# A change to a kernel

A Trainium2 kernel in raw Bass. Each change is traced through the code before it is run; then its result is given, and at the end why.

## The inputs

From the reference program:

~~~python
D_MODEL = 1024
BATCH = 1
SEQ = 256
DEPTH = 2
GRID_W = 64
CTX_LEN = 256
N_MIXERS = 3
N_MOD = 9
FFN_HIDDEN = 256 * ((8 * D_MODEL + 767) // 768)
FFN_RESIDUAL = 0.5
DN_HEAD_DIM = 128
DN_HEADS = D_MODEL // DN_HEAD_DIM
DN_CONV = 5
DN_CHUNK = 64
SWA_HEAD_DIM = 64
SWA_HEADS = D_MODEL // SWA_HEAD_DIM
SWA_KV_HEADS = SWA_HEADS // 4
WINDOW = 128
ATTN_BLOCK = 128
RET_HEADS = 4
RET_QK_DIM = D_MODEL // RET_HEADS
RET_V_DIM = 2 * RET_QK_DIM
RET_CHUNK = 128
ROPE_BASE = 10000.0
EPS = 1e-6
DEPTH_2 = 1
MEM_LEN = 256
NEG_INF = -1e30
CONV_DIM = D_MODEL
CONV_KERNEL = 31
SSD_INNER = 2 * D_MODEL
SSD_HEAD_DIM = 64
SSD_HEADS = SSD_INNER // SSD_HEAD_DIM
SSD_GROUPS = 4
SSD_STATE = 128
SSD_CONV = 4
SSD_CHUNK = 128
SSD_XBC = SSD_INNER + 2 * SSD_GROUPS * SSD_STATE
ATTN_HEADS = 16
ATTN_KV_HEADS = 4
ATTN_HEAD_DIM = 64
ATTN_DIM = ATTN_HEADS * ATTN_HEAD_DIM
ATTN_KV_DIM = ATTN_KV_HEADS * ATTN_HEAD_DIM
ATTN_WINDOW = 128
REL_BUCKETS = 32
REL_MAX_DIST = 128
XATTN_HEADS = 4
def setup_inputs(seed=0):
    out = dict(first_inputs(seed))
    for name, value in second_inputs(seed + 1).items():
        if name != "x":
            out[name + "_2"] = value
    return out
def setup_inputs(seed=0):
    import zlib
    import numpy as np
    out = dict(_drawn_inputs(seed))
    spreads = {}
    factors = {'norm_g': 5.744,
     'dn_o_gain': 8.0,
     'swa_q_gain': 8.0,
     'swa_k_gain': 8.0,
     'swa_sink': 8.0,
     'rel_table_2': 28.777,
     'norm_mix_2': 4.604,
     'gate_bias_2': 31.88,
     'conv_dw_b_2': 31.827,
     'conv_ln_g_2': 39.525,
     'conv_ln_b_2': 184.73,
     'ssd_conv_b_2': 32.759,
     'ssd_D_2': 200.0,
     'ssd_norm_g_2': 30.564,
     'attn_q_norm_2': 8.0,
     'attn_k_norm_2': 8.0,
     'attn_sinks_2': 200.0,
     'norm_xattn_2': 8.0,
     'norm_mem_2': 8.0,
     'xattn_q_norm_2': 8.0,
     'xattn_k_norm_2': 8.0,
     'norm_mlp_2': 14.176}
    for name, (base, spread) in spreads.items():
        noise = np.random.default_rng([zlib.crc32(name.encode()), seed]).standard_normal(out[name].shape)
        drawn = base * np.exp(spread * noise) if base else spread * noise
        out[name] = __import__('jax').numpy.asarray(drawn.astype(out[name].dtype))
    for name, factor in factors.items():
        out[name] = (out[name] * factor).astype(out[name].dtype)
    return out
~~~

## The kernel

This version passes the check below. Parts that the changes do not touch are left out, as marked.

~~~python
from contextlib import ExitStack
import concourse.bass as bass
from concourse import mybir
F32 = mybir.dt.float32
F32R = mybir.dt.float32r
ACT = mybir.ActivationFunctionType
ALU = mybir.AluOpType
AX_X = mybir.AxisListType.X
P = 128
D = 1024
KT = D // P
CTX, LAT = 256, 256
TOK = CTX + LAT
# ... lines 14 to 17 left out
UNIT = 8
LANDS, SLOTS = 3, 4
# ... lines 20 to 26 stand in the diff
class Progress:
    def __init__(self, sem, steps, counted):
        self.sem, self.steps, self.counted, self.count = sem, steps, counted, 0
    def mark(self, *names):
        self.count += 1
        for name in names:
            assert self.steps.setdefault(name, self.count) == self.count, f"two steps are called {name}"
        return self.sem, 1
    def after(self, *name):
        if name not in self.steps:
            assert not self.counted, f"nothing makes {name}"
            return self.sem, 1
        return self.sem, self.steps[name]
# ... lines 40 to 70 left out
class Kit:
# ... lines 72 to 74 left out
        self.PE, self.AC, self.DV, self.PO = (
            Progress(sem(name), steps.setdefault(name, {}), counted)
            for name in ("pe_done", "act_done", "dve_done", "pool_done"))
# ... lines 78 to 86 left out
        self.B = [ctx.enter_context(nc.psum_tensor(f"bank{b}", [P, BANK], F32)) for b in range(8)]
        self.C = {}
# ... lines 89 to 107 left out
    def places(self):
        at = self.at
# ... lines 110 to 117 left out
        self.pieces = f("ada_pieces", 132, 256)
        self.qkv, self.z, self.convs = f("dn_qkv", 32, 24, TOK), f("dn_z", 80, KT, TOK), f("dn_convs", 96, 4, TOK)
# ... lines 120 to 131 stand in the diff
        self.q1, self.k1, self.v1 = f("swa_q", 32, KT, LAT), f("swa_k", 40, 2, TOK), f("swa_v", 44, 4, 256)
        self.o1_hi, self.o1_lo = r("swa_o_hi", 48, KT, LAT), r("swa_o_lo", 56, KT, LAT)
# ... lines 134 to 162 left out
def feed_act(k, act, limit):
    F = k.F
    while F.hi_made < limit:
# ... lines 166 to 169 left out
        k.nc.scalar.activation(k.WH[:, u % SLOTS, :], k.W[:, u % LANDS, :], ACT.Copy).then_inc(*k.AC.mark(("unit hi", u)))
        F.hi_made += 1
def feed_pool(k, pool, limit):
    F = k.F
    while F.lo_made < limit:
        u = F.lo_made
        pool.wait_ge(*k.AC.after("unit hi", u))
        k.nc.gpsimd.tensor_tensor(k.WL[:, u % SLOTS, :], k.W[:, u % LANDS, :], k.WH[:, u % SLOTS, :].bitcast(F32),
                                  ALU.subtract).then_inc(*k.PO.mark(("unit lo", u)))
# ... lines 179 to 184 left out
def tile_parts(k, pe, stream, tile, width=P):
    per = 1024 // width
    u, at = k.F.base[stream] + tile // per, tile % per * width
    if at == 0:
        pe.wait_ge(*k.PO.after("unit lo", u))
    return k.WH[:, u % SLOTS, at:at + width], k.WL[:, u % SLOTS, at:at + width]
def linear(k, pe, st, stream, n_tiles, depth, x, tokens, freed, ready=None, first=1, beside=None):
    nc = k.nc
    def one(n, d):
        t = d * first + n if n < first else n * depth + d
        w = tile_parts(k, pe, stream, t)
        mm = three(nc, k.B[n % 4][:, 0:tokens], w, x(d), d == 0, d == depth - 1)
        names = []
        if t % UNIT == UNIT - 1:
            names.append(("unit used", k.F.unit(stream, t)))
        if d == depth - 1:
            names.append((st, "acc", n))
        if names:
            mm.then_inc(*k.PE.mark(*names))
# ... lines 204 to 225 left out
    slot, before = ada_slot(u)
# ... lines 227 to 229 left out
    slot, before = ada_slot(u)
# ... lines 231 to 247 left out
        mm = nc.tensor.matmul(k.B[7][:, 8 * m:8 * m + 8], k.pieces[:, m * P:(m + 1) * P], k.C["sel"], start=True, stop=True)
# ... lines 249 to 261 left out
    at = slice(4 * u - 12, 4 * u + 4)
# ... lines 263 to 295 left out
def stat_pe(k, pe, st, d, tokens, bank=4):
    pe.wait_ge(*k.AC.after(st, "sq", d))
    for c in range(tokens // P):
        mm = k.nc.tensor.matmul(k.B[bank][:, c:c + 1], k.sq[:, d % 2, c * P:(c + 1) * P], k.C["ones"][:, 0:1],
                                start=d == 0 and c == 0, stop=d == KT - 1, skip_group_check=True)
# ... lines 301 to 308 left out
def sums_act(k, act, st, d, src, ready):
# ... lines 310 to 313 left out
    to = k.sq[:, d % 2, 0:tokens] if d else k.sqs[:, 0:tokens]
# ... lines 315 to 321 left out
def rms_act(k, act, st, tokens, bank=4):
# ... lines 323 to 325 left out
def spread_pe(k, pe, st, tokens, bank=5):
    pe.wait_ge(*k.DV.after(st, "r"))
    for c in range(tokens // P):
        mm = k.nc.tensor.transpose(k.B[bank][:, c * P:(c + 1) * P], k.rr[:, c:c + 1].to_broadcast([P, P]), k.C["ident"])
# ... lines 330 to 342 left out
def norm_x_dve(k, dve, st, d, src, work, tokens, bank=5):
# ... lines 344 to 351 left out
def norm_dve(k, dve, st, src, work, tokens, parts, bank=5):
# ... lines 353 to 416 left out
    def after(n):
        if beside is not None:
            beside(n)
# ... lines 420 to 446 left out
QKV, DN_TILES = 24, 33
flat = lambda t: t.rearrange("p a b -> p (a b)")
ck = lambda t, c: t[:, c * P:(c + 1) * P]
# ... lines 450 to 472 left out
                mm = nc.tensor.transpose(k.B[5][:, c * 32:(c + 1) * 32], k.abt[0:32, c * P:(c + 1) * P], k.C["ident"][0:32, 0:32])
# ... lines 474 to 490 left out
                    mm = nc.tensor.transpose(ck(k.B[bank], c), column(k.rr, m * 4 + c).to_broadcast([P, P]), k.C["ident"])
# ... lines 492 to 494 left out
def delta_act(k, act):
    nc, st = k.nc, "dn"
    B, dg, tmp = k.B, k.dg, k.ab_tmp
    ab = B[5][:, 0:128].rearrange("p (x w h) -> p x w h", w=2, h=8)
    for n in range(DN_TILES):
# ... lines 500 to 503 left out
        elif n <= QKV:
            m = n - 1
            act.wait_ge(*k.DV.after(st, "conv", m))
            nc.scalar.activation(k.qkv[:, m, :], k.convs[:, m % 4, :], ACT.Silu).then_inc(*k.AC.mark((st, "qkv", m)))
            if m < 16:
                act.wait_ge(*k.AC.after(st, "qkv", m))
                if m >= 2:
                    act.wait_ge(*k.PE.after(st, "stat", m - 2))
                nc.scalar.activation(k.sq[:, m % 2, :], k.qkv[:, m, :], ACT.Square).then_inc(*k.AC.mark((st, "sq", m)))
            if m == 1:
                act.wait_ge(*k.DV.after(st, "|x|"))
                nc.scalar.activation(dg["beta"][:].rearrange("p (x h) -> p x h", h=8), ab[:, :, 1, :],
                                     ACT.Sigmoid).then_inc(*k.AC.mark((st, "beta")))
# ... lines 517 to 520 left out
            if m == 5:
                act.wait_ge(*k.DV.after(st, "to end"))
                nc.scalar.activation(dg["eg_neg"][:], B[5][:, 128:192], ACT.Exp).then_inc(*k.AC.mark((st, "eg")))
                nc.scalar.activation(dg["ea"][:], B[5][:, 192:256], ACT.Exp).then_inc(*k.AC.mark((st, "ea")))
                nc.scalar.activation(dg["ekd"][:], dg["ekd"][:], ACT.Exp).then_inc(*k.AC.mark((st, "ekd")))
# ... lines 526 to 528 left out
        else:
            m = n - 1 - QKV
            act.wait_ge(*k.PE.after(st, "acc", n))
# ... lines 532 to 550 left out
def delta_dve(k, dve):
    nc, st = k.nc, "dn"
    B, dg, tmp, C = k.B, k.dg, k.ab_tmp, k.C
    ab = B[5][:, 0:128].rearrange("p (x w h) -> p x w h", w=2, h=8)
    eights = lambda t: t.rearrange("p (x h) -> p x h", h=8)
    for n in range(1, DN_TILES):
        m = n - 1
        if m < QKV:
            dve.wait_ge(*k.PE.after(st, "acc", n))
# ... lines 560 to 566 left out
        if m == 2:
# ... lines 568 to 570 left out
            nc.vector.scalar_tensor_tensor(dg["g"][:], tmp[:, 3], -1.0, C["dn_a_log"], ALU.mult, ALU.mult).then_inc(*k.DV.mark((st, "g")))
        if m == 5:
            dve.wait_ge(*k.PE.after(st, "sums"))
            nc.vector.tensor_copy(dg["gc"][:], B[5][:, 128:192]).then_inc(*k.DV.mark((st, "gc")))
            dve.wait_ge(*k.DV.after(st, "gc"))
            nc.vector.tensor_tensor(dg["ekd"][:], B[5][:, 192:256], dg["gc"][:], ALU.subtract).then_inc(*k.DV.mark((st, "to end")))
        if m == 6:
            dve.wait_ge(*k.AC.after(st, "ekd"))
            nc.vector.tensor_scalar(dg["eg_neg"][:], dg["eg_neg"][:], -1.0, None, ALU.mult).then_inc(*k.DV.mark((st, "-eg")))
# ... lines 580 to 583 left out
        if m >= QKV:
            for j in (m - QKV, m - QKV + 8):
                dve.wait_ge(*k.PE.after(st, "spread", j))
                nc.vector.scalar_tensor_tensor(k.qkv[:, j, :], k.qkv[:, j, :], P ** -0.5 if j < 8 else 1.0, B[5 + j // 8][:],
                                               ALU.mult, ALU.mult).then_inc(*k.DV.mark((st, "normed", j)))
def four(k, bank, lhs, rhs, name):
    for c in range(CHUNKS):
        mm = k.nc.tensor.matmul(ck(bank, c), lhs[:, c, :], rhs[:, c, :], start=True, stop=True)
    mm.then_inc(*k.PE.mark(name))
# ... lines 593 to 601 stand in the diff
        mm = k.nc.tensor.transpose(ck(bank, c), src(c), k.C["ident"])
    mm.then_inc(*k.PE.mark(name))
def ktok(k, i):
    return k.qkv[:, 16 + i, :].rearrange("p (c n) -> p c n", c=CHUNKS)
def head_kv_pe(k, pe, i):
    if i == 0:
        pe.wait_ge(*k.DV.after("dn", "normed", 15))
    else:
        pe.wait_ge(*k.AC.after("head", i - 2, "wt", 1) if i >= 2 else k.DV.after("head", 0, "qkt", 1))
# ... lines 611 to 617 left out
def head_kq_pe(k, pe, i):
    kh, qh = k.qkv[:, 8 + i, :], k.qkv[:, i, :]
    for bank, rhs, name, d in ((k.B[6], kh, "kk", 0), (k.B[7], qh, "kq", 1)):
        pe.wait_ge(*k.AC.after("head", i, "egb", d))
        pe.wait_ge(*k.DV.after("head", i, "dd", d, 3))
# ... lines 623 to 640 stand in the diff
    pe.wait_ge(*k.AC.after("head", i, "ys", d))
    if i + 1 < DN_HEADS:
        pe.wait_ge(*k.DV.after("head", i + 1, "qkt", 1))
    four(k, k.B[6 + d], ktok(k, i), k.ps[d], ("head", i, "wT", d))
def head_vn_pe(k, pe, i, t, d):
    c = ORDER[d][t]
    if t:
        pe.wait_ge(*k.AC.after("head", i, "wt", d))
        pe.wait_ge(*k.DV.after("head", i, "state", t - 1, d))
        k.nc.tensor.matmul(ck(k.B[2 + d], c), k.wt[d][:, c, :], k.S[d][:], start=False, stop=True,
                           skip_group_check=True).then_inc(*k.PE.mark(("head", i, "vn", t, d)))
def head_o_pe(k, pe, i, t, d):
    nc, c, p = k.nc, ORDER[d][t], i % 3
    if t == 0 and d == 0 and i:
# ... lines 655 to 660 stand in the diff
                     skip_group_check=True).then_inc(*k.PE.mark(("head", i, "o", t, d)))
    if t < CHUNKS - 1:
        pe.wait_ge(*k.AC.after("head", i, "vnd", t, d))
        nc.tensor.matmul(ck(k.B[5], d), ktok(k, i)[:, c, :], k.vnd[d][:], start=True,
                         stop=True).then_inc(*k.PE.mark(("head", i, "ds", t, d)))
def head_stat_pe(k, pe, i):
    pe.wait_ge(*k.AC.after("head", i, "sq_o"))
    for c in range(CHUNKS):
        mm = k.nc.tensor.matmul(k.B[5][:, 256 + c:257 + c], ck(k.osq, c), k.C["ones"][:, 0:1], start=True, stop=True)
    mm.then_inc(*k.PE.mark(("head", i, "stat")))
def heads_pe(k, pe):
# ... lines 672 to 690 stand in the diff
            if i and s <= CHUNKS:
# ... lines 692 to 751 stand in the diff
    def tokens(i):
# ... lines 753 to 755 left out
        nc.scalar.activation(w4(k.vtok[i % 2]), B[6][:], ACT.Copy).then_inc(*k.AC.mark(("head", i, "vtok")))
        act.wait_ge(*k.PE.after("head", i, "kT"))
        nc.scalar.activation(k.qkv[:, 16 + i, :], B[7][:], ACT.Copy).then_inc(*k.AC.mark(("head", i, "ktok")))
    def growth(i, d):
        act.wait_ge(*k.PE.after("head", i, "gcb", d))
        if i >= 3:
            act.wait_ge(*k.PE.after("head", i - 3, "o", 3, d))
        nc.scalar.activation(w4(k.qg[i % 3][d]), B[6 + d][:], ACT.Exp).then_inc(*k.AC.mark(("head", i, "egb", d)))
# ... lines 764 to 779 stand in the diff
        at = slice(4 * (i + 1 - n), 4 * (i + 1))
        nc.scalar.activation(k.rms[:, at], k.ostat[:, at], ACT.Sqrt, scale=1.0 / P, bias=k.C["eps"]).then_inc(*k.AC.mark(("head", i, "rms")))
    tokens(0)
    for d in range(2):
# ... lines 784 to 803 stand in the diff
                    if i >= 2:
                        act.wait_ge(*k.PE.after("head", i - 2, "vn", 3, d))
                    nc.scalar.activation(w4(k.wt[d]), B[6 + d][:], ACT.Copy).then_inc(*k.AC.mark(("head", i - 1, "wt", d)))
            if i and s < CHUNKS:
                for d in range(2):
# ... lines 809 to 814 left out
                    nc.scalar.activation(k.vnd[d][:], k.vnew[d][:], ACT.Identity,
                                         scale=column(dg["ekd"], (d * 4 + c) * 8 + i - 1)).then_inc(*k.AC.mark(("head", i - 1, "vnd", s - 1, d)))
            if i and s == 5:
                act.wait_ge(*k.PE.after("head", i - 1, "o", 3, 1))
# ... lines 819 to 835 stand in the diff
    for i in range(DN_HEADS):
        act.wait_ge(*k.DV.after("head", i, "out"))
        nc.scalar.activation(k.o_hi[:, i, :], k.z[:, i, :], ACT.Copy).then_inc(*k.AC.mark(("head", i, "o hi")))
def heads_dve(k, dve):
    nc, B, dg, C = k.nc, k.B, k.dg, k.C
    w4 = lambda t: flat(t[:])
    per_chunk = lambda t, c, d, i: column(t, (c * 2 + d) * 8 + i)
    def differences(i, d):
        dve.wait_ge(*k.AC.after("head", i, "egb", d))
        if i >= 3:
            dve.wait_ge(*k.PE.after("head", i - 3, "o", 3, d))
        for c in range(CHUNKS):
            nc.vector.scalar_tensor_tensor(k.qkt[i % 3][d][:, c, :], ck(B[6 + d], c), column(dg["gc"], (d * 4 + c) * 8 + i),
                                           C["behind"][:, d, :], ALU.subtract, ALU.add).then_inc(*k.DV.mark(("head", i, "dd", d, c)))
# ... lines 850 to 876 stand in the diff
                    dve.wait_ge(*k.PE.after("head", i - 1, "vn", s - 1, d) if s > 1 else k.PE.after("head", i - 1, "u", d))
                    if s > 1:
                        dve.wait_ge(*k.PE.after("head", i - 1, "ds", s - 2, d))
# ... lines 880 to 891 stand in the diff
                    dve.wait_ge(*k.PE.after("head", i - 1, "ds", s - 1, 1))
                    if s > 1:
                        dve.wait_ge(*k.DV.after("head", i - 1, "state", s - 2, d))
                        ins = nc.vector.scalar_tensor_tensor(k.S[d][:], k.S[d][:], column(dg["ea"], (d * 4 + c) * 8 + i - 1),
                                                             ck(B[5], d), ALU.mult, ALU.add)
# ... lines 897 to 909 stand in the diff
                nc.vector.scalar_tensor_tensor(z, B[4][:], C["dn_o_gain"], z, ALU.mult, ALU.mult).then_inc(*k.DV.mark(("head", i - 1, "gated")))
        if i:
            dve.wait_ge(*k.PE.after("head", i - 1, "stat"))
            nc.vector.tensor_copy(k.ostat[:, 4 * i - 4:4 * i], B[5][:, 256:260]).then_inc(*k.DV.mark(("head", i - 1, "ostat")))
# ... lines 914 to 920 left out
def heads_end_dve(k, dve):
    nc = k.nc
    for half in range(2):
        at = slice(16 * half, 16 * half + 16)
        dve.wait_ge(*k.AC.after("head", 4 * half + 3, "rms"))
        nc.vector.reciprocal(k.rr[:, at], k.rms[:, at]).then_inc(*k.DV.mark(("head", 4 * half + 3, "r")))
    for i in range(DN_HEADS):
        z = k.z[:, i, :]
        dve.wait_ge(*k.PE.after("head", i, "spread"))
        nc.vector.tensor_tensor(z, z, k.B[4 + i % 4][:], ALU.mult).then_inc(*k.DV.mark(("head", i, "out")))
def heads_end_pool(k, pool):
    for i in range(DN_HEADS):
        pool.wait_ge(*k.AC.after("head", i, "o hi"))
        k.nc.gpsimd.tensor_tensor(k.o_lo[:, i, :], k.z[:, i, :], k.o_hi[:, i, :].bitcast(F32),
                                  ALU.subtract).then_inc(*k.PO.mark(("head", i, "o lo")))
# ... lines 936 to 941 left out
        self.n_tokens, self.first, self.blocks = n_tokens, first, blocks
# ... lines 943 to 949 left out
        mm = k.nc.tensor.matmul(k.B[bank][:, at + 2 * c:at + 2 * c + 2], k.sq[:, n % 2, c * P:(c + 1) * P], sel,
                                start=True, stop=True)
    mm.then_inc(*k.PE.mark((st, name + " stat", n)))
def small_spread_pe(k, pe, st, name, n, chunks, bank, col, to):
# ... lines 954 to 957 left out
            mm = k.nc.tensor.matmul(half(k.B[bank], hh)[:, to + c * P:to + (c + 1) * P], r, k.C["ident"], start=True, stop=True)
    mm.then_inc(*k.PE.mark((st, name + " spread", n)))
# ... lines 960 to 1063 left out
    nc, st, C = k.nc, w.st, k.C
# ... lines 1065 to 1102 left out
def window_heads_pe(k, pe, w):
    nc, st = k.nc, w.st
    q_done = "q roped" if w.rope else "q normed"
    def turned(n, x):
        a, b, kt = keys_of(w, x)
        pe.wait_ge(*k.DV.after(st, "p", n, x))
        if x >= 2 or n:
            pe.wait_ge(*k.AC.after(st, "pt", *((n, x - 2) if x >= 2 else (n - 1, x + 2))))
        for t in range(kt):
            mm = nc.tensor.transpose(k.B[4 + x % 2][:, blk(t)], w.sc[:, n % 2, x, blk(t)], k.C["ident"])
        mm.then_inc(*k.PE.mark((st, "pT", n, x)))
# ... lines 1114 to 1116 left out
        at = (2 * (n // 4) + hh) * HEAD
# ... lines 1118 to 1139 left out
def window_heads_act(k, act, w):
    nc, st = k.nc, w.st
    mx, nm, sums, es, tot, rt, sk = ([w.cols[:, p, m, :] for p in range(2)] for m in range(7))
# ... lines 1143 to 1163 left out
def window_heads_dve(k, dve, w, mask, fill=lambda n: None):
    nc, st = k.nc, w.st
    mx, nm, sums, es, tot, rt, sk = ([w.cols[:, p, m, :] for p in range(2)] for m in range(7))
# ... lines 1167 to 1218 left out
    for at in range(KT):
# ... lines 1220 to 1302 left out
        mm = three(k.nc, k.B[2][:, 0:LAT], tile_parts(k, pe, stream, t), (hi[:, d, :], lo[:, d, :]), d == 0, d == KT - 1)
    mm.then_inc(*k.PE.mark(("unit used", k.F.unit(stream, t)), (st, "acc", n)))
def beside_dve(k, dve, j):
    bank = k.B[2][:, 0:LAT]
# ... lines 1307 to 1334 left out
                mm = nc.tensor.transpose(k.B[5][:, blk(c)], k.rr[:, 8 + c:9 + c].to_broadcast([P, P]), k.C["ident"])
# ... lines 1336 to 1342 left out
                mm = nc.tensor.transpose(k.B[6][:, blk(c)], k.rr[:, 10 + c:11 + c].to_broadcast([P, P]), k.C["ident"])
# ... lines 1344 to 1350 left out
        mm = nc.tensor.transpose(k.B[1][:, t * 32:(t + 1) * 32], k.dtt[0:32, t * P:(t + 1) * P], k.C["ident"][0:32, 0:32])
# ... lines 1352 to 1407 left out
        mm = nc.tensor.transpose(k.B[4][:, g * P:(g + 1) * P], state_in(g)[:, 0:P], k.C["ident"])
# ... lines 1409 to 1453 left out
            mm = nc.tensor.transpose(k.B[3 + j % 2][:, blk(c)], k.xbc[:, j, blk(c)], k.C["ident"])
# ... lines 1455 to 1506 left out
def ssd_heads_act(k, act):
# ... lines 1508 to 1522 left out
    def decay(j):
        act.wait_ge(*k.DV.after("ssd", "dd", j, 3))
        nc.scalar.activation(flat(k.dec2[:, j % 3]), flat(k.dec2[:, j % 3]), ACT.Exp).then_inc(*k.AC.mark(("ssd", "dec", j)))
# ... lines 1526 to 1555 left out
def ssd_heads_dve(k, dve):
    nc, sg, C = k.nc, k.sg, k.C
# ... lines 1558 to 1599 left out
    pairs = t[:, 32:48].rearrange("p (g j c) -> p g j c", j=2, c=2)
# ... lines 1601 to 1622 left out
            mm = nc.tensor.transpose(k.B[4 + g][:, blk(c)], k.rr[:, 2 * g + c:2 * g + c + 1].to_broadcast([P, P]), k.C["ident"])
        if g == 0:
            for c in range(2):
                mm = nc.tensor.transpose(k.B[4][:, blk(2 + c)], k.rr[:, 8 + c:9 + c].to_broadcast([P, P]), k.C["ident"])
# ... lines 1627 to 1644 left out
    nc, C = k.nc, k.C
# ... lines 1646 to 1716 left out
    at = (0 if st == "cross k" else 8) + n // 2 * 2
# ... lines 1718 to 1721 left out
        mm = k.nc.tensor.matmul(k.B[7][:, at + c:at + c + 1], k.xsq[:, n % 2, blk(c)], k.C["ones"][:, 0:1],
                                start=n == 0 and c == 0, stop=n % 2 == 1, skip_group_check=True)
    mm.then_inc(*k.PE.mark((st, "stat", n)))
def cross_spread_pe(k, pe, st):
    at = 0 if st == "cross k" else 8
# ... lines 1727 to 1742 left out
    at = 0 if st == "cross k" else 8
# ... lines 1744 to 1766 left out
    at = 0 if st == "cross k" else 8
# ... lines 1768 to 1776 left out
def cross_heads_pe(k, pe):
# ... lines 1778 to 1786 left out
    def turned(x):
        pe.wait_ge(*k.DV.after("cross", "p", x))
        if x >= 2:
            pe.wait_ge(*k.AC.after("cross", "pt", x - 2))
        for t in range(2):
            mm = nc.tensor.transpose(k.B[4 + x % 2][:, blk(t)], k.xsc[:, x % 4, blk(t)], k.C["ident"])
        mm.then_inc(*k.PE.mark(("cross", "pT", x)))
# ... lines 1794 to 1812 left out
def cross_heads_act(k, act):
    nc = k.nc
    mx, nm, sums, rt = (k.xcols[:, n, :] for n in range(4))
# ... lines 1816 to 1834 left out
def cross_heads_dve(k, dve):
    nc = k.nc
    mx, nm, sums, rt = (k.xcols[:, n, :] for n in range(4))
# ... lines 1838 to 1908 left out
    norm, up, down, l, n, tokens, after, units = MLPS[st]
# ... lines 1910 to 1914 left out
    norm, up, down, l, n, tokens, after, units = MLPS[st]
# ... lines 1916 to 1918 left out
    norm, up, down, l, n, tokens, after, units = MLPS[st]
# ... lines 1920 to 1923 left out
    norm, up, down, l, n, tokens, after, units = MLPS[st]
# ... lines 1925 to 2093 left out
def pool_program(k, pool):
    norm = lambda st, where: norm_pool(k, pool, st, *where[1:])
    first, lat, second = first_norm(k, TOK), first_norm(k, LAT), second_norm(k)
# ... lines 2097 to 2129 left out
def sp_program(k, sp, out):
# ... lines 2131 to 2135 left out
    def level():
        sp.wait_ge(*k.DV.after("ada mod", ADA_DELTA[-1]))
        sp.dma_start(k.level[:], dram["late_level"]).then_inc(k.level_landed, 16)
# ... lines 2139 to 2146 left out
    def mem():
        sp.wait_ge(*k.PE.after("attn out", "acc", KT - 1))
        sp.dma_start(k.mem[:], dram["late_mem"]).then_inc(k.mem_landed, 16)
    skew = k.nc.dram_tensor(f"skew{int(k.counted)}", [P, 16, 384], F32, kind="Internal").ap()
    late = {F.base["w_dn"] + 27: level, F.base["w_down10"] + 10: rope, F.base["w_swa_q"]: rel,
# ... lines 2152 to 2212 left out
def rows(a, *shape):
    import numpy as np
    return np.broadcast_to(a.reshape(shape), (P, *shape))
def shape_constants(c, t):
    import numpy as np
    f = np.float32
    j, i = np.arange(P)[:, None], np.arange(P)[None, :]
# ... lines 2220 to 2229 stand in the diff
    c["sel"] = (np.arange(P)[:, None] // 32 * 2 + np.arange(P)[:, None] % 32 - np.where(np.arange(P)[:, None] % 32 < 2, 0, 99) == np.arange(8)[None, :]).astype(f)
    c["sel64"] = (np.arange(P)[:, None] // HEAD == np.arange(2)[None, :]).astype(f)
    c["until"] = np.stack([a.astype(f) for a in ahead], 1)
# ... lines 2233 to 2239 stand in the diff
    c["rot"] = rot
    n = np.arange(LAT)
    inv = (f(10000.0) ** (-np.arange(16, dtype=f) / f(16))).astype(f)
    ang = np.concatenate([(n // 64).astype(f)[:, None] * inv, (n % 64).astype(f)[:, None] * inv], 1)
    t["late_rope"] = np.stack([np.tile(fn(ang).astype(f).T, (4, 1)) for fn in (np.cos, np.sin)], 1)
# ... lines 2245 to 2253 left out
def layout_first(I, c, t):
    import numpy as np
    two = lambda a: np.stack([a, a], -1)
# ... lines 2257 to 2262 left out
    dn = I["dn_w_in"][0]
# ... lines 2264 to 2280 left out
def layout_second(I, c, t):
    import numpy as np
    I = {n[:-2]: (a if n in ("mem_2", "rel_table_2") else a[0]) for n, a in I.items() if n.endswith("_2")}
# ... lines 2284 to 2328 left out
~~~

## The check

Each version is built for the chip and then run in the instruction-level simulator with its race detector on. The run must end, and the outputs must be finite and agree with the reference within bounds. A version can fail by a data race, a semaphore race, a deadlock, NaN or inf, wrong values, a read of memory that it has not written, or a refusal by the build. The simulator fills memory that was never written with NaN and refuses most reads of bytes that still belong to an earlier tile.

## Change 1, to the kernel above

~~~diff
--- before.py
+++ after.py
@@ -20,7 +20,8 @@
 KB = 1024
 ADA_FIRST = 8
 CHUNKS = TOK // P
-LEVELS = 7
+BLK, SMALL = 32, 5
+LAST = 6
 DN_HEADS = D // P
 ORDER = ((0, 1, 2, 3), (1, 0, 3, 2))
 INNER, GROUPS = 16, 4
@@ -120,12 +121,17 @@
         self.abt, self.ab_tmp = f("dn_abt", 104, TOK), f("dn_ab_tmp", 106, 4, 64)
         self.dg = {n: f("dn_" + n, 133 + .25 * m, 64) for m, n in enumerate(("g", "beta", "gc", "eg_neg", "ekd", "ea"))}
         self.o_hi, self.o_lo = r("dn_o_hi", 32, KT, TOK), r("dn_o_lo", 48, KT, TOK)
-        self.level = f("dn_level", 126, 2 * LEVELS, P)
+        self.level = f("dn_level", 126, 2 * SMALL + 1, BLK)
         two = lambda name, kb: [[f(f"dn_{name}{p}{d}", kb + 4 * p + 2 * d, CHUNKS, P) for d in range(2)] for p in range(2)]
         one = lambda name, kb: [f(f"dn_{name}{d}", kb + 2 * d, CHUNKS, P) for d in range(2)]
-        self.qkt, self.qg, self.lm, self.Y = two("qkt", 0) + [one("qkt2", 20)], two("qg", 8) + [one("qg2", 100)], one("lm", 16), two("y", 24)
+        small = lambda name, kb: [[f(f"dn_{name}{p}{d}", kb + p + .5 * d, CHUNKS, BLK) for d in range(2)] for p in range(2)]
+        self.qkt, self.qg, self.Y = two("qkt", 0) + [one("qkt2", 20)], two("qg", 8) + [one("qg2", 100)], one("y", 24)
+        self.lm = [f(f"dn_lm{d}", 16 + 2 * d, SMALL, CHUNKS, BLK) for d in range(2)]
+        self.yb, self.xb, self.ad = small("yb", 28), small("xb", 30), [f(f"dn_ad{d}", 134.5 + .5 * d, CHUNKS, BLK) for d in range(2)]
+        self.xt, self.pb = f("dn_xt", 127.5, CHUNKS, 64), [f(f"dn_pb{d}", 128.5 + .5 * d, CHUNKS, BLK) for d in range(2)]
+        self.p6 = f("dn_p6", 129.5, CHUNKS, 64)
         self.vtok = [f(f"dn_vtok{p}", 96 + 2 * p, CHUNKS, P) for p in range(2)]
-        self.at_, self.XT, self.ps, self.wt = one("at", 104), one("xt", 108), one("ps", 112), one("wt", 116)
+        self.at_, self.ps, self.wt = two("at", 104), one("ps", 112), one("wt", 116)
         self.vnew, self.vnd, self.S = ([f(f"dn_{n}{d}", 120 + m + .5 * d, P) for d in range(2)] for m, n in enumerate(("vnew", "vnd", "state")))
         self.osq, self.ostat = f("dn_osq", 124, TOK), f("dn_ostat", 123, 32)
         self.rope, self.window = f("rope", 124, 2, LAT), f("window", 126, 2, TOK)
@@ -593,9 +599,19 @@
 def quadrant(d):
     halves = slice(0, 64), slice(64, P)
     return halves[d], halves[1 - d]
-def four_last(k, bank, to, lhs, rhs, at, name):
+def block(b):
+    return slice(b * BLK, (b + 1) * BLK)
+def pairs(d):
+    return ((0, 1), (2, 3)) if d == 0 else ((1, 0), (3, 2))
+def blocks(k, bank, at, which, lhs, rhs, name):
     for c in range(CHUNKS):
-        mm = k.nc.tensor.matmul(bank[to, c * P + at:c * P + at + 64], lhs(c), rhs(c), start=True, stop=True)
+        for rows, to in which:
+            mm = k.nc.tensor.matmul(bank[block(to), at + c * BLK:at + (c + 1) * BLK], lhs(rows, to, c), rhs(rows, to, c), start=True, stop=True)
+    mm.then_inc(*k.PE.mark(name))
+EACH = [(b, b) for b in range(P // BLK)]
+def four_last(k, bank, to, lhs, rhs, name):
+    for c in range(CHUNKS):
+        mm = k.nc.tensor.matmul(bank[to, c * 64:c * 64 + 64], lhs(c), rhs(c), start=True, stop=True)
     mm.then_inc(*k.PE.mark(name))
 def turns(k, bank, src, name):
     for c in range(CHUNKS):
@@ -623,18 +639,42 @@
         for c in range(CHUNKS):
             mm = k.nc.tensor.matmul(ck(bank, c), ck(kh, c), ck(rhs, c), start=True, stop=True)
         mm.then_inc(*k.PE.mark(("head", i, name)))
-def head_first_turn_pe(k, pe, i, d):
-    pe.wait_ge(*k.PO.after("head", i, "y0", d))
-    if i:
-        pe.wait_ge(*k.DV.after("head", i - 1, "y", LEVELS - 1, d))
-    turns(k, k.B[d], lambda c: k.Y[i % 2][d][:, c, :], ("head", i, "yT", 0, d))
+def head_p_pe(k, pe, i, s, d):
+    p = i % 2
+    pe.wait_ge(*k.DV.after("head", i, "x", s - 1, d))
+    if s < SMALL:
+        pe.wait_ge(*k.PO.after("head", i, "lm", s, d))
+        if s == 1 and i:
+            pe.wait_ge(*k.DV.after("head", i - 1, "y", LAST, d))
+        blocks(k, k.B[d], 0, EACH, lambda r, q, c: k.lm[d][block(r), s - 1, c, :], lambda r, q, c: k.xb[p][d][block(r), c, :], ("head", i, "p", s, d))
+    elif s == SMALL:
+        blocks(k, k.B[d], 0, pairs(d), lambda r, q, c: k.at_[p][d][block(r), c, block(q)], lambda r, q, c: k.xb[p][d][block(r), c, :],
+               ("head", i, "p", s, d))
+    else:
+        r, q = quadrant(d)
+        pe.wait_ge(*k.PO.after("head", i, "xt", d))
+        four_last(k, k.B[d], q, lambda c: k.at_[p][d][r, c, q], lambda c: k.xt[r, c, :], ("head", i, "p", s, d))
+def head_dy_pe(k, pe, i, s, d):
+    p = i % 2
+    pe.wait_ge(*k.AC.after("head", i, "ps", s, d))
+    if s < SMALL:
+        blocks(k, k.B[d], 0, EACH, lambda r, q, c: k.pb[d][block(r), c, :], lambda r, q, c: k.yb[p][d][block(r), c, :], ("head", i, "dy", s, d))
+    elif s == SMALL:
+        second = [(q, r) for r, q in pairs(d)]
+        blocks(k, k.B[d], 0, second, lambda r, q, c: k.pb[d][block(r), c, :], lambda r, q, c: k.yb[p][d][block(r), c, :], ("head", i, "dy", s, d))
+        q = pairs(d)[d][1]
+        blocks(k, k.B[d], 128, [(q, q)], lambda r, q, c: k.yb[p][d][block(r), c, :], lambda r, q, c: k.pb[d][block(r), c, :], ("head", i, "dx", d))
+    else:
+        r, q = quadrant(d)
+        pe.wait_ge(*k.PO.after("head", i, "wide", d))
+        four_last(k, k.B[d], r, lambda c: k.p6[q, c, :], lambda c: k.Y[d][q, c, q], ("head", i, "dy", s, d))
 def head_u_pe(k, pe, i, d):
     nc = k.nc
-    pe.wait_ge(*k.DV.after("head", i, "y", LEVELS - 1, d))
+    pe.wait_ge(*k.DV.after("head", i, "y", LAST, d))
     if i:
         pe.wait_ge(*k.DV.after("head", i - 1, "vnew", 3, d))
     for c in range(CHUNKS):
-        mm = nc.tensor.matmul(ck(k.B[2 + d], c), k.Y[i % 2][d][:, c, :], k.vtok[i % 2][:, c, :], start=c == 0, stop=True,
+        mm = nc.tensor.matmul(ck(k.B[2 + d], c), k.Y[d][:, c, :], k.vtok[i % 2][:, c, :], start=c == 0, stop=True,
                               skip_group_check=True)
     mm.then_inc(*k.PE.mark(("head", i, "u", d)))
 def head_w_pe(k, pe, i, d):
@@ -655,6 +695,7 @@
         pe.wait_ge(*k.DV.after("head", i - 1, "gated"))
         pe.wait_ge(*k.AC.after("head", i - 1, "sq_o"))
     if t:
+        pe.wait_ge(*k.PO.after("head", i, "qg", d))
         nc.tensor.matmul(ck(k.B[4], c), k.S[d][:], k.qg[p][d][:, c, :], start=False, stop=False, skip_group_check=True)
     pe.wait_ge(*k.DV.after("head", i, "vnew", t, d))
     nc.tensor.matmul(ck(k.B[4], c), k.vnew[d][:], k.qkt[p][d][:, c, :], start=t == 0 and d == 0, stop=True,
@@ -672,19 +713,11 @@
     head_kv_pe(k, pe, 0)
     head_decay_pe(k, pe, 0)
     head_kq_pe(k, pe, 0)
-    for d in range(2):
-        head_first_turn_pe(k, pe, 0, d)
     for i in range(DN_HEADS + 1):
         levels, after = i < DN_HEADS, i + 1 < DN_HEADS
-        for s in range(1, LEVELS):
+        for s in range(1, LAST + 1):
             for d in range(2 if levels else 0):
-                pe.wait_ge(*k.PO.after("head", i, "lm", s, d))
-                pe.wait_ge(*k.AC.after("head", i, "x", s - 1, d))
-                if s < LEVELS - 1:
-                    four(k, k.B[d], k.lm[d], k.XT[d], ("head", i, "p", s, d))
-                else:
-                    r, q = quadrant(d)
-                    four_last(k, k.B[d], q, lambda c: k.lm[d][r, c, q], lambda c: k.XT[d][r, c, r], r.start, ("head", i, "p", s, d))
+                head_p_pe(k, pe, i, s, d)
             if s == 1 and i:
                 for d in range(2):
                     head_w_pe(k, pe, i - 1, d)
@@ -692,60 +725,85 @@
                 for d in range(2):
                     head_vn_pe(k, pe, i - 1, s - 1, d)
             for d in range(2 if levels else 0):
-                pe.wait_ge(*k.AC.after("head", i, "ps", s, d))
-                if s < LEVELS - 1:
-                    four(k, k.B[d], k.ps[d], k.Y[i % 2][d], ("head", i, "dy", s, d))
-                else:
-                    r, q = quadrant(d)
-                    four_last(k, k.B[d], r, lambda c: k.ps[d][q, c, r], lambda c: k.Y[i % 2][d][q, c, q], q.start, ("head", i, "dy", s, d))
+                head_dy_pe(k, pe, i, s, d)
             if i and s <= CHUNKS:
                 for d in range(2):
                     head_o_pe(k, pe, i - 1, s - 1, d)
             if i and s == 6:
                 head_stat_pe(k, pe, i - 1)
-            if after and s == 2:
+            if after and s == KV_SLOT:
                 head_kv_pe(k, pe, i + 1)
-            if after and s == 3:
+            if after and s == DECAY_SLOT:
                 head_decay_pe(k, pe, i + 1)
-            if after and s == 5:
+            if after and s == KQ_SLOT:
                 head_kq_pe(k, pe, i + 1)
-            for d in range(2 if levels and s < LEVELS - 1 else 0):
-                pe.wait_ge(*k.DV.after("head", i, "y", s, d))
-                turns(k, k.B[d], lambda c: k.Y[i % 2][d][:, c, :], ("head", i, "yT", s, d))
         for d in range(2 if levels else 0):
-            if after:
-                head_first_turn_pe(k, pe, i + 1, d)
             head_u_pe(k, pe, i, d)
-def by_chunk(bank):
-    return bank[:].rearrange("p (c t) -> p c t", c=CHUNKS)
+KV_SLOT, DECAY_SLOT, KQ_SLOT = 1, 2, 4
+def by32(bank):
+    return bank.rearrange("p (c t) -> p c t", c=CHUNKS)
 def level_mask(k, d, s):
-    return k.level[:, d * LEVELS + s, :].unsqueeze(1).to_broadcast([P, CHUNKS, P])
+    return k.level[:, d * SMALL + s, :].unsqueeze(1).to_broadcast([P, CHUNKS, BLK])
 def heads_pool(k, pool):
     nc = k.nc
-    ident = k.C["ident"].unsqueeze(1).to_broadcast([P, CHUNKS, P])
+    ident = k.level[:, 2 * SMALL, :].unsqueeze(1).to_broadcast([P, CHUNKS, BLK])
+    def masks(i, d):
+        y, ad, p = k.yb[i % 2][d], k.ad[d], i % 2
+        pool.wait_ge(*k.DV.after("head", i, "at", d, 3))
+        if i:
+            pool.wait_ge(*k.PO.after("head", i - 1, "lm", SMALL - 1, d))
+        for b in range(P // BLK):
+            if b:
+                pool.wait_ge(*k.PO.after("head", i, "ad", d, b - 1))
+            nc.gpsimd.tensor_copy(ad[block(b)], k.at_[p][d][block(b), :, block(b)]).then_inc(*k.PO.mark(("head", i, "ad", d, b)))
+        pool.wait_ge(*k.PO.after("head", i, "ad", d, P // BLK - 1))
+        if i >= 2:
+            pool.wait_ge(*k.PE.after("head", i - 2, "dx", d))
+            pool.wait_ge(*k.PO.after("head", i - 2, "wide", d))
+        nc.gpsimd.tensor_tensor(y[:], ad[:], level_mask(k, d, 0), ALU.mult).then_inc(*k.PO.mark(("head", i, "ym", d)))
+        pool.wait_ge(*k.PO.after("head", i, "ym", d))
+        nc.gpsimd.tensor_tensor(y[:], ident, y[:], ALU.subtract).then_inc(*k.PO.mark(("head", i, "y0", d)))
+        for s in range(1, SMALL):
+            if i:
+                pool.wait_ge(*k.PE.after("head", i - 1, "p", s, d))
+            nc.gpsimd.tensor_tensor(k.lm[d][:, s - 1], ad[:], level_mask(k, d, s), ALU.mult).then_inc(*k.PO.mark(("head", i, "lm", s, d)))
+    def spread(i, d):
+        y, x = k.yb[i % 2][d], k.xb[i % 2][d]
+        pool.wait_ge(*k.DV.after("head", i, "x", SMALL - 1, d))
+        pool.wait_ge(*(k.PE.after("head", i - 1, "p", LAST, d) if i else k.PO.after("xt zero")))
+        mine = (0, 1) if d == 0 else (2, 3)
+        for n, b in enumerate(mine):
+            if n:
+                pool.wait_ge(*k.PO.after("head", i, "xt part", d))
+            nc.gpsimd.tensor_copy(k.xt[block(b), :, block(b % 2)], x[block(b)]).then_inc(*k.PO.mark(("head", i, "xt" if n else "xt part", d)))
+        if i:
+            pool.wait_ge(*k.PE.after("head", i - 1, "u", d))
+            pool.wait_ge(*k.AC.after("head", i - 1, "ys", d))
+        else:
+            pool.wait_ge(*k.PO.after("whole zero", d))
+        for b in range(P // BLK):
+            pool.wait_ge(*(k.PO.after("head", i, "wide part", d, b - 1) if b else k.PO.after("head", i, "xt", d)))
+            nc.gpsimd.tensor_copy(k.Y[d][block(b), :, block(b)], y[block(b)]).then_inc(
+                *k.PO.mark(("head", i, "wide", d) if b == P // BLK - 1 else ("head", i, "wide part", d, b)))
+    def queries(i, d):
+        pool.wait_ge(*k.AC.after("head", i, "egb", d))
+        nc.gpsimd.tensor_tensor(flat(k.qg[i % 3][d][:]), flat(k.qg[i % 3][d][:]), k.qkv[:, i, :], ALU.mult).then_inc(*k.PO.mark(("head", i, "qg", d)))
+    pool.wait_ge(*k.PE.after("dn", "acc", DN_TILES - 1))
+    for d in range(2):
+        nc.gpsimd.memset(k.Y[d][:], 0.0).then_inc(*k.PO.mark(("whole zero", d)))
     pool.wait_ge(k.level_landed, 16)
+    nc.gpsimd.memset(k.xt[:], 0.0).then_inc(*k.PO.mark(("xt zero",)))
+    for d in range(2):
+        masks(0, d)
+    for d in range(2):
+        queries(0, d)
     for i in range(DN_HEADS):
-        y = k.Y[i % 2]
+        for d in range(2 if i + 1 < DN_HEADS else 0):
+            queries(i + 1, d)
         for d in range(2):
-            pool.wait_ge(*k.DV.after("head", i, "at", d, 3))
-            if i >= 2:
-                pool.wait_ge(*k.PE.after("head", i - 2, "u", d))
-                pool.wait_ge(*k.AC.after("head", i - 2, "ys", d))
-            nc.gpsimd.tensor_tensor(y[d][:], k.at_[d][:], level_mask(k, d, 0), ALU.mult).then_inc(*k.PO.mark(("head", i, "ym", d)))
-            pool.wait_ge(*k.PO.after("head", i, "ym", d))
-            nc.gpsimd.tensor_tensor(y[d][:], ident, y[d][:], ALU.subtract).then_inc(*k.PO.mark(("head", i, "y0", d)))
-        for s in range(1, LEVELS):
-            for d in range(2):
-                if s >= 2:
-                    pool.wait_ge(*k.PE.after("head", i, "p", s - 1, d))
-                elif i:
-                    pool.wait_ge(*k.PE.after("head", i - 1, "p", LEVELS - 1, d))
-                part = (slice(0, P), slice(0, CHUNKS), slice(0, P))
-                if s == LEVELS - 1:
-                    r, q = quadrant(d)
-                    part = (slice(0, P), slice(0, CHUNKS), q)
-                nc.gpsimd.tensor_tensor(k.lm[d][part], k.at_[d][part], level_mask(k, d, s)[part],
-                                        ALU.mult).then_inc(*k.PO.mark(("head", i, "lm", s, d)))
+            spread(i, d)
+        for d in range(2 if i + 1 < DN_HEADS else 0):
+            masks(i + 1, d)
 def heads_act(k, act):
     nc, B, dg = k.nc, k.B, k.dg
     w4 = lambda t: flat(t[:])
@@ -764,16 +822,13 @@
     def decay(i, d):
         act.wait_ge(*k.DV.after("head", i, "dd", d, 3))
         nc.scalar.activation(w4(k.qkt[i % 3][d]), w4(k.qkt[i % 3][d]), ACT.Exp).then_inc(*k.AC.mark(("head", i, "dec", d)))
-    def first_x(i, d):
-        act.wait_ge(*k.PE.after("head", i, "yT", 0, d))
+    def ys(i, d):
+        act.wait_ge(*k.DV.after("head", i, "y", LAST, d))
+        act.wait_ge(*k.PO.after("head", i, "wide", d))
         if i:
-            act.wait_ge(*k.PE.after("head", i - 1, "p", LEVELS - 1, d))
-        nc.scalar.activation(w4(k.XT[d]), B[d][:], ACT.Copy).then_inc(*k.AC.mark(("head", i, "x", 0, d)))
-    def ys(i, d):
-        act.wait_ge(*k.DV.after("head", i, "y", LEVELS - 1, d))
-        act.wait_ge(*k.PE.after("head", i, "dy", LEVELS - 1, d))
+            act.wait_ge(*k.PE.after("head", i - 1, "wT", d))
         for c in range(CHUNKS):
-            nc.scalar.activation(k.ps[d][:, c, :], k.Y[i % 2][d][:, c, :], ACT.Identity,
+            nc.scalar.activation(k.ps[d][:, c, :], k.Y[d][:, c, :], ACT.Identity,
                                  scale=column(dg["eg_neg"], (d * 4 + c) * 8 + i)).then_inc(*k.AC.mark(*([("head", i, "ys", d)] if c == 3 else [])))
     def root(i, n):
         act.wait_ge(*k.DV.after("head", i, "ostat"))
@@ -784,20 +839,18 @@
         growth(0, d)
     for d in range(2):
         decay(0, d)
-    for d in range(2):
-        first_x(0, d)
     for i in range(DN_HEADS + 1):
         levels, after = i < DN_HEADS, i + 1 < DN_HEADS
-        for s in range(1, LEVELS):
+        for s in range(1, LAST + 1):
             for d in range(2 if levels else 0):
                 act.wait_ge(*k.PE.after("head", i, "p", s, d))
                 if s == 1 and i:
-                    act.wait_ge(*k.PE.after("head", i - 1, "wT", d))
-                ps, bank = k.ps[d][:], by_chunk(B[d])
-                if s == LEVELS - 1:
-                    r, q = quadrant(d)
-                    ps, bank = ps[q, :, r], bank[q, :, r]
-                nc.scalar.activation(ps, bank, ACT.Copy).then_inc(*k.AC.mark(("head", i, "ps", s, d)))
+                    act.wait_ge(*k.PE.after("head", i - 1, "dx", d))
+                if s < LAST:
+                    nc.scalar.activation(flat(k.pb[d][:]), B[d][:, 0:P], ACT.Copy).then_inc(*k.AC.mark(("head", i, "ps", s, d)))
+                else:
+                    q = quadrant(d)[1]
+                    nc.scalar.activation(flat(k.p6[q]), B[d][q, 0:256], ACT.Copy).then_inc(*k.AC.mark(("head", i, "ps", s, d)))
             if i and s == 1:
                 for d in range(2):
                     act.wait_ge(*k.PE.after("head", i - 1, "wT", d))
@@ -819,17 +872,12 @@
                 nc.scalar.activation(k.osq[:], B[4][:], ACT.Square).then_inc(*k.AC.mark(("head", i - 1, "sq_o")))
             if i == 5 and s == 1:
                 root(3, 4)
-            if after and s == 2:
+            if after and s == KV_SLOT:
                 tokens(i + 1)
+            if after and s in (2, 3):
+                growth(i + 1, s - 2)
             if after and s in (3, 4):
-                growth(i + 1, s - 3)
-            if after and s in (4, 5):
-                decay(i + 1, s - 4)
-            for d in range(2 if levels and s < LEVELS - 1 else 0):
-                act.wait_ge(*k.PE.after("head", i, "yT", s, d))
-                nc.scalar.activation(w4(k.XT[d]), B[d][:], ACT.Copy).then_inc(*k.AC.mark(("head", i, "x", s, d)))
-        for d in range(2 if after else 0):
-            first_x(i + 1, d)
+                decay(i + 1, s - 3)
         for d in range(2 if levels else 0):
             ys(i, d)
     root(7, 4)
@@ -850,27 +898,57 @@
     def products(i, d):
         dve.wait_ge(*k.PE.after("head", i, "kk"))
         dve.wait_ge(*k.AC.after("head", i, "dec", d))
-        if i:
-            dve.wait_ge(*k.PO.after("head", i - 1, "lm", LEVELS - 1, d))
+        if i >= 2:
+            dve.wait_ge(*k.PE.after("head", i - 2, "p", LAST, d))
         for c in range(CHUNKS):
-            nc.vector.scalar_tensor_tensor(k.at_[d][:, c, :], ck(B[6], c), per_chunk(dg["beta"], c, d, i), k.qkt[i % 3][d][:, c, :],
+            nc.vector.scalar_tensor_tensor(k.at_[i % 2][d][:, c, :], ck(B[6], c), per_chunk(dg["beta"], c, d, i), k.qkt[i % 3][d][:, c, :],
                                            ALU.mult, ALU.mult).then_inc(*k.DV.mark(("head", i, "at", d, c)))
     def queries(i):
-        for d in range(2):
-            dve.wait_ge(*k.AC.after("head", i, "egb", d))
-            nc.vector.tensor_tensor(w4(k.qg[i % 3][d]), w4(k.qg[i % 3][d]), k.qkv[:, i, :], ALU.mult).then_inc(*k.DV.mark(("head", i, "qg", d)))
         for d in range(2):
             dve.wait_ge(*k.PE.after("head", i, "kq"))
             dve.wait_ge(*k.DV.after("head", i, "at", d, 3))
             nc.vector.tensor_tensor(w4(k.qkt[i % 3][d]), w4(k.qkt[i % 3][d]), B[7][:], ALU.mult).then_inc(*k.DV.mark(("head", i, "qkt", d)))
     for d in range(2):
         differences(0, d)
+    def sums(i, s, d):
+        y, dy = k.yb[i % 2][d], B[d][:, 0:P]
+        dve.wait_ge(*k.PE.after(*(("head", i, "dx", d) if s == SMALL else ("head", i, "dy", s, d))))
+        if s < SMALL:
+            nc.vector.tensor_tensor(flat(y[:]), flat(y[:]), dy, ALU.subtract).then_inc(*k.DV.mark(("head", i, "y", s, d)))
+        elif s == SMALL:
+            x = pairs(d)[d]
+            if i == 0:
+                dve.wait_ge(*k.PO.after("whole zero", 1))
+                dve.wait_ge(*k.PO.after("xt zero"))
+            nc.vector.tensor_scalar(k.xt[block(x[1]), :, block(x[0] % 2)], by32(B[d][block(x[1]), P:2 * P]), -1.0, None,
+                                    ALU.mult).then_inc(*k.DV.mark(("head", i, "x", s, d)))
+            if i:
+                dve.wait_ge(*k.PE.after("head", i - 1, "u", d))
+                dve.wait_ge(*k.AC.after("head", i - 1, "ys", d))
+            for n, (r, q) in enumerate(pairs(d)):
+                nc.vector.tensor_scalar(k.Y[d][block(r), :, block(q)], by32(dy[block(r)]), -1.0, None,
+                                        ALU.mult).then_inc(*k.DV.mark(("head", i, "y", s, d) if n else ("head", i, "y part", s, d)))
+        else:
+            r, q = quadrant(d)
+            nc.vector.tensor_scalar(k.Y[d][r, :, q], B[d][r, 0:256].rearrange("p (c t) -> p c t", c=CHUNKS), -1.0, None,
+                                    ALU.mult).then_inc(*k.DV.mark(("head", i, "y", s, d)))
+    def turned(i, s, d):
+        if s:
+            dve.wait_ge(*k.DV.after("head", i, "y", s, d))
+        else:
+            dve.wait_ge(*k.PO.after("head", i, "y0", d))
+            if i >= 2:
+                dve.wait_ge(*k.PE.after("head", i - 2, "p", SMALL, d))
+                dve.wait_ge(*k.PO.after("head", i - 2, "xt", d))
+        nc.vector.transpose(flat(k.xb[i % 2][d][:]), flat(k.yb[i % 2][d][:])).then_inc(*k.DV.mark(("head", i, "x", s, d)))
     for d in range(2):
         products(0, d)
     queries(0)
+    for d in range(2):
+        turned(0, 0, d)
     for i in range(DN_HEADS + 1):
         levels, after = i < DN_HEADS, i + 1 < DN_HEADS
-        for s in range(1, LEVELS):
+        for s in range(1, LAST + 1):
             if i and s <= CHUNKS:
                 for d in range(2):
                     c = ORDER[d][s - 1]
@@ -880,12 +958,9 @@
                     nc.vector.tensor_scalar(k.vnew[d][:], ck(B[2 + d], c), per_chunk(dg["beta"], c, d, i - 1), None,
                                             ALU.mult).then_inc(*k.DV.mark(("head", i - 1, "vnew", s - 1, d)))
             for d in range(2 if levels else 0):
-                y, bank = k.Y[i % 2][d][:], by_chunk(B[d])
-                if s == LEVELS - 1:
-                    r, q = quadrant(d)
-                    y, bank = y[r, :, q], bank[r, :, q]
-                dve.wait_ge(*k.PE.after("head", i, "dy", s, d))
-                nc.vector.tensor_tensor(y, y, bank, ALU.subtract).then_inc(*k.DV.mark(("head", i, "y", s, d)))
+                sums(i, s, d)
+            for d in range(2 if levels and s < SMALL else 0):
+                turned(i, s, d)
             if i and s < CHUNKS:
                 for d in range(2):
                     c = ORDER[d][s - 1]
@@ -897,13 +972,15 @@
                     else:
                         ins = nc.vector.tensor_copy(k.S[d][:], ck(B[5], d))
                     ins.then_inc(*k.DV.mark(("head", i - 1, "state", s - 1, d)))
-            if after and s in (3, 4):
-                differences(i + 1, s - 3)
+            if after and s in (2, 3):
+                differences(i + 1, s - 2)
             if after and s == 5:
                 for d in range(2):
                     products(i + 1, d)
             if after and s == 6:
                 queries(i + 1)
+                for d in range(2):
+                    turned(i + 1, 0, d)
             if i and s == 5:
                 dve.wait_ge(*k.AC.after("head", i - 1, "sq_o"))
                 z = k.z[:, i - 1, :]
@@ -2220,10 +2297,11 @@
     ahead = [j <= i, j >= i]
     level = []
     for d in range(2):
-        for s in range(LEVELS):
+        for s in range(SMALL):
             b = 1 << s
             late, early = (i, j) if d == 0 else (j, i)
-            level.append((i // (2 * b) == j // (2 * b)) & (late // b % 2 == 1) & (early // b % 2 == 0))
+            level.append(((i // (2 * b) == j // (2 * b)) & (late // b % 2 == 1) & (early // b % 2 == 0))[0:BLK, 0:BLK])
+    level.append(np.eye(BLK, dtype=bool))
     c["ident"] = np.eye(P, dtype=f)
     c["ones"] = np.ones((P, P), f)
     c["eps"] = np.full((P, 1), EPS, f)
@@ -2233,7 +2311,7 @@
     c["behind"] = np.stack([np.where(a, f(0), f(-1e30)) for a in ahead], 1)
     c["eps_width"] = np.full((P, 1), EPS * HEAD, f)
     c["eps_xattn"] = np.full((P, 1), EPS * 256, f)
-    t["late_level"] = np.stack([a.astype(f) for a in level], 1)
+    t["late_level"] = np.tile(np.stack([a.astype(f) for a in level], 1), (P // BLK, 1, 1))
     rot = np.zeros((P, P), f)
     for m in range(P):
         rot[(m + 32, m) if m % HEAD < 32 else (m - 32, m)] = -1 if m % HEAD < 32 else 1
~~~

### Trace

1. Hunks in order.
   - Constants: `LEVELS` goes; `BLK, SMALL = 32, 5` and `LAST = 6` arrive.
   - `places`: `level` shrinks. `Y` becomes one per direction at 24, with `yb` at 28, `xb` at 30, `ad` at 134.5, `xt` at 127.5, `pb` at 128.5 and `p6` at 129.5. `at_` becomes two per direction, and `XT` goes.
   - `blocks`, `pairs` and `four_last`: 32-row matmuls into `B[0]` and `B[1]`.
   - `head_first_turn_pe` is replaced by `head_p_pe` and `head_dy_pe`.
   - `head_o_pe`: waits for Pool `qg`.
   - `heads_pe`: new slots 1, 2 and 4; the `yT` turns go.
   - `heads_pool`: `masks`, `spread`, `queries` and zero memsets.
   - `heads_act`: `first_x` goes; `pb`/`p6` copies replace the `ps` copies.
   - `heads_dve`: `sums` and `turned` (a 32x32 transpose); `qg` leaves.
   - Constants: masks are cut to 32x32 and tiled four times, plus an identity.

2. Layout. `level` holds 11·32·4 = 1408 bytes at 126 KiB and ends at 127.375. `xt` is 1 KiB from 127.5 to 128.5, `pb` reaches 129.5 and `p6` reaches 130.5. All of that lies inside the old 7 KiB `level`. `yb` covers 28 to 30 and `xb` 30 to 32. `at_` covers 104 to 112, taking the place of `XT`.
   `lm` is 5·4·32·4 = 2560 bytes at a pitch of 2 KiB, so does direction 0 run into direction 1? Indices are `s - 1` with s from 1 to 4, so slots 0 to 3 fill exactly 2048 bytes. Slot 4 is never touched. `ad` at 134.5 to 135.5 has neighbours in omitted lines.

3. Algebra for d=0. Rows of `at_` are early and columns late. `pairs(0)` = (0,1),(2,3). At s=5, p writes block 1 with A01ᵀX0. `second` = (1,0),(3,2) then writes Y0·A01·Y1 to partitions 0:32 and the like to 64:96. `dx` uses q = 1 and writes partitions 32:64, columns 128:256. `sums` copies its negative to `xt[block(1), :, block(0)]`.
   For d=1, `pairs(1)[1]` = (3,2), so `dx` sits in block 2 and goes to `xt[block(2), :, block(1)]`. `spread` fills the diagonal blocks with `mine` = (0,1) or (2,3). The corner left over is zero from the memset. The values agree with a block inverse.

4. DVE transpose. The Trainium skill's VectorE page says this path transposes each 32x32 block independently. That is what `xb[block b, c]` needs, since each chunk is 32 columns wide. Legal and right.

5. First reads of the zeroed memory. In head 0 the DVE waits for `("whole zero", 1)` and `("xt zero")` before it writes `xt` and `Y`. Pool's own `spread` waits for the same marks. The memset of `Y` at 24 follows PE `("dn", "acc", 32)`. Ordered.

6. Reuse of `yb`, `xb` and `at_` by parity. `masks(2)` waits for head 0's `dx` and `wide`. `turned(2,0)` waits for head 0's p at 5 and `xt`. `products(2)` waits for head 0's p at 6, the last reader of `at_`. `pb` is rewritten only after p s, which follows dy s-1 on TensorE, where the skill says matmuls complete in program order. These close.

7. Row tiles sharing a bank: `EACH` sends row tile b to column quadrant b, and at s=5 each output quadrant in one call has a single source. The measured collision between row tiles is for one bank and one quadrant, so it does not arise inside a call.

8. Hand-back of `B[d]` between levels. For s = 2 to 5, p s waits for `("head", i, "x", s - 1, d)`. For x at 1 to 4 that mark is on the transpose, which waits for y of the same level, the last DVE read of the bank. So p at 2 to 5 is safe.

9. The s = 6 trip: is x at 5 also the last read of the bank? In `sums` at s == SMALL the order is:
   - `k.xt[...]` from `B[d][block(x[1]), P:2 * P]`, marked `("head", i, "x", s, d)`;
   - the waits for head i-1's `u` and `ys`, if i is nonzero;
   - two writes of `k.Y[d][block(r), :, block(q)]` reading `by32(dy[block(r)])`, marked `y part` and then `y`.

   The x mark therefore comes before both reads of `dy`.
   With d=0, the second `y` copy has r = 2 and reads `B[0]` partitions 64:96, columns 0:128. TensorE at s=6 has `r, q = quadrant(0)` = 0:64, 64:128. `four_last` writes `B[0][64:128, c*64:c*64+64]`, columns 0:256. The two footprints overlap on partitions 64:96, columns 0:128.

10. Does another wait order them? `head_p_pe` at s=6 has only DVE x at 5 and Pool `xt`. Pool's `xt` copies in `spread` wait for DVE x at 4, `("xt zero")` or the previous head's p at 6, and Pool's own marks. None reaches y at 5. Between dx and p at 6 in `heads_pe`, s = 5 meets no slot: `head_o_pe` stops at s = 4, and the kv, decay and kq slots are 1, 2 and 4. The ScalarE `ps` at 6 comes after p. Nothing makes TensorE wait for y at 5 before p at 6.

11. Direction 1: `pairs(1)` = (1,0),(3,2) gives reads of partitions 32:64 and 96:128. `quadrant(1)` makes p at 6 write partitions 0:64 of `B[1]`. Partitions 32:64 overlap in the same way. For later heads the DVE also waits for `u` and `ys` between the x mark and these reads, so the window is wider.
    The PSUM page of the Trainium skill says a TensorE write and a VectorE read on one bank and quadrant at the same time collide, and colliding reads return wrong data.

12. Remaining places. `head_u_pe` needs `wide` and y at 6: dy at 6 waited for `wide` earlier on TensorE, and y at 6 is waited for. `ps` in `ys` waits for head i-1's `wT`. Pool's `queries(i+1)` precedes `spread(i)` and needs `egb`, made at slots 2 and 3, before p at 6 is required. No cycle shows in the printed lines. Matmuls on row tile 96 are among the starts the skill permits.

13. Weighing. Layout, algebra and parity reuse hold. The unordered pair is the DVE `y` copy at s=5 against TensorE's p at 6, in both directions and every head from head 0. No printed wait separates them, so the race detector should report it before values matter. The smaller risks are `ad`'s unseen neighbours and builder rules on 32-row tiles. The forecast is a data race on `B[0]` or `B[1]`.

Verdict before the run: it fails with a data race (chance of passing: 7 in 100).

### Result

The version failed with a data race.

~~~text
PsumBankConflict: PSUM bank conflict (core 0): PE WRITE(bank0) and the earlier DVE READ(bank0) both use PSUM bank 0, partitions 64-95, and nothing orders them: the earlier instruction is DVE instruction #323 and engine PE is only synchronized with DVE instructions through #321.
Prior Instruction I-29566 : DVE TensorScalarPtr out=[dt.float32@dn_y0_93_set+32864:[[512, 32], [128, 4], [1, 32]]] in=[dt.float32@bank0_set+32768:[[512, 32], [1, 128]], -1] op0=AluOpType.mult reverse0=False op1=AluOpType.bypass reverse1=False apply_transpose=False is_tensor_scalar_addr=False is_scalar_tensor_tensor=False is_tensor_tensor_scan=False negate_second_output=False  update:S[dve_done]++1
Current Instruction I-11686 :  PE Matmult wait:S[pool_done]>=148 out=[dt.float32@bank0_set+32768:[[512, 64], [1, 64]]] in=[dt.float32@dn_xt_107_set:[[256, 64], [1, 64]], dt.float32@dn_at00_113_set+64:[[512, 64], [1, 64]]] start_tensor_calc=True stop_tensor_calc=True tile_size=(64, 64) tile_position=(0, 64) 
~~~

## Trying a fix

Steps 9 and 10 found this. DVE #323 is head 0's second `y` copy at s = 5, reading bank 0, partitions 64-95; #321 is the `x` mark for which `head_p_pe` waits. The PE write is p at 6, so it must wait for `y` at SMALL, in both directions.

~~~diff
--- before.py
+++ after.py
@@ -653,4 +653,5 @@
     else:
         r, q = quadrant(d)
+        pe.wait_ge(*k.DV.after("head", i, "y", SMALL, d))
         pe.wait_ge(*k.PO.after("head", i, "xt", d))
         four_last(k, k.B[d], q, lambda c: k.at_[p][d][r, c, q], lambda c: k.xt[r, c, :], ("head", i, "p", s, d))
~~~

The `y` mark follows both bank reads and, on TensorE, also orders the `Y` block that dy at 6 reads. No cycle arises: y at 5 needs only `dx`, the zero marks and the previous head's `u` and `ys`, all issued earlier. No count or space changes. The remaining risk is a second fault that the first one hid, likely around the small tiles' neighbours in left-out lines. Chance of passing: 80 in 100.

The patched version passed the check.

The run confirms that the race is gone and that the added wait makes no deadlock; no version was run on a chip. The patch cures the fault: p at 6 now follows the last DVE read of the bank. It keeps p at 6 from running beside either `y` copy of its direction. In direction 1 the copy that shares a quadrant with p at 6 is the first, marked `y part`, so the wait on `y` there asks for one copy more than p at 6 itself needs. The `x` wait stays in front, redundant there since `y` has the higher count. The run shows no other place that needs mending.

## Why change 1 failed

Two engines that touch one PSUM bank and quadrant must be ordered. The rule comes from the message and the Trainium skill's PSUM page; by that page an overlap on the chip raises an error, and a matmul landing first would also replace the unread `dy`. On the chip the results can therefore be wrong (not run). Before the change, the `yT` turns waited for `y`, ScalarE made x from them, and p waited for x.

The trace in hindsight. The forecast was right, and steps 9 and 10 decided it. One detail of step 1 is false, without bearing on the verdict: `four_last` makes 64-row matmuls, not 32-row ones, as `quadrant(d)` and the message's `tile_size=(64, 64)` show. Step 13 speaks of one unordered pair, but it was not the only one: in direction 1, dy at 6 reads `k.Y[d][q, c, q]`, which holds a block that the first `y` copy at 5 writes. The same wait orders it. Step 11 is false where it says that the waits for `u` and `ys` widen the window: TensorE issues head i-1's `u` before dx, and dx follows ScalarE's `ps` at 5, which ScalarE issues after head i-1's `ys`. Both waits are therefore already met once the DVE has waited for dx.

Direction 1, step 11, is not named by the message, but follows from the same lines and is covered by the same repair. Step 2 left the neighbours of `ad` to omitted lines; the printed `dg` entries end at 134.5 KiB, where `ad` starts, and what lies above is unseen. The patched version leaves that layout and the 32-row tiles unchanged, so the check accepts both.

To carry over. When one stage of a loop splits its read of a PSUM bank into several instructions with separate marks, check that the next matmul into that bank is ordered after the last read in the quadrants that it writes. The mark that delivers its operand may come before that read.
